# A change to a kernel

A Trainium2 kernel in raw Bass. Each change is traced through the code before it is run; then its result is given, and at the end why.

## The inputs

From the reference program:

~~~python
D_MODEL = 1024
BATCH = 1
SEQ = 1024
DEPTH = 1
DEC_BATCH = 8
DEC_SEQ = 16
PAST_LEN = 512
CHUNK = 64
Q_BLOCK = 128
N_HEADS = 8
QK_NOPE = 64
QK_ROPE = 32
V_HEAD = 64
Q_LORA = 256
KV_LORA = 128
ROPE_THETA = 10000.0
MLA_SCALE = (QK_NOPE + QK_ROPE) ** -0.5
CONV_WIDTH = 512
CONV_K = 3
MIX_WIDTH = N_HEADS * V_HEAD + CONV_WIDTH
IN_WIDTH = Q_LORA + KV_LORA + QK_ROPE + 3 * CONV_WIDTH
SPLITS = [Q_LORA, Q_LORA + KV_LORA, Q_LORA + KV_LORA + QK_ROPE,
          Q_LORA + KV_LORA + QK_ROPE + CONV_WIDTH, Q_LORA + KV_LORA + QK_ROPE + 2 * CONV_WIDTH]
N_MEM = 256
X_HEADS = 4
X_HEAD_DIM = D_MODEL // X_HEADS
X_SCALE = X_HEAD_DIM ** -0.5
N_GROUPS = 4
EXPERTS_PER_GROUP = 8
N_EXPERTS = N_GROUPS * EXPERTS_PER_GROUP
TOP_K = 2
D_EXPERT = 512
MOE_BLOCK = 128
ALPHA = (2 * DEPTH) ** 0.25
BETA = (8 * DEPTH) ** -0.25
LN_EPS = 1e-5
RMS_EPS = 1e-6
kernel_name = "hybrid_mla_shortconv_hiermoe_stream_step"
~~~

The reference program's inputs, by name, type and shape:

~~~text
x_prompt: float32 [1, 1024, 1024]
x_sample: float32 [8, 16, 1024]
cache_kv_latent: float32 [1, 8, 512, 128]
cache_k_rope: float32 [1, 8, 512, 32]
cache_conv: float32 [1, 8, 2, 512]
cache_mem_k: float32 [1, 8, 256, 4, 256]
cache_mem_v: float32 [1, 8, 256, 4, 256]
mem_prompt: float32 [1, 256, 1024]
w_in: float32 [1, 1024, 1952]
q_norm_g: float32 [1, 256]
kv_norm_g: float32 [1, 128]
w_uq: float32 [1, 256, 768]
w_ukv: float32 [1, 128, 1024]
conv_w: float32 [1, 3, 512]
w_out: float32 [1, 1024, 1024]
ln1_g: float32 [1, 1024]
ln1_b: float32 [1, 1024]
w_xq: float32 [1, 1024, 1024]
w_xk: float32 [1, 1024, 1024]
w_xv: float32 [1, 1024, 1024]
w_xo: float32 [1, 1024, 1024]
ln2_g: float32 [1, 1024]
ln2_b: float32 [1, 1024]
w_router_group: float32 [1, 1024, 4]
b_router_group: float32 [1, 4]
w_router_expert: float32 [1, 1024, 32]
b_router_expert: float32 [1, 4, 8]
w_exp_gate: float32 [1, 32, 1024, 512]
w_exp_up: float32 [1, 32, 1024, 512]
w_exp_down: float32 [1, 32, 512, 1024]
ln3_g: float32 [1, 1024]
ln3_b: float32 [1, 1024]
~~~

## The kernel

This version passes the check below. Parts that the changes do not touch are left out, as marked.

~~~python
import concourse.bass as bass
from concourse import mybir
from contextlib import ExitStack, contextmanager
def consts_table():
    import numpy as np
    p = np.arange(128)
    ident = np.eye(128, dtype=np.float32)
    tri = (p[:, None] < p[None, :]).astype(np.float32)
    ones = np.ones((128, 128), np.float32)
    half = 16
    inv = (np.float32(10000.0) ** (-np.arange(half, dtype=np.float32) / np.float32(half))).astype(np.float32)
    rope = np.zeros((128, 9, 64), np.float32)
# ... lines 13 to 21 left out
class Count:
    def __init__(self, name):
        self.name, self.fixed, self.local, self.turn = name, 0, 0, None
    def next(self, by=1):
        self.local += by
        return by
    def value(self):
        own = self.fixed + self.local
        return own if self.turn is None else own + self.turn[0] * self.turn[1]
# ... lines 31 to 36 left out
def encoder_layer_kernel(nc, A, O):
    f32, f32r, i32, u32 = mybir.dt.float32, mybir.dt.float32r, mybir.dt.int32, mybir.dt.uint32
    ALU, ACT, AX = mybir.AluOpType, mybir.ActivationFunctionType, mybir.AxisListType
    ds = bass.ds
    P, D, NT, PT = 128, 1024, 9, 8
    NB, ROWS, PAST = 8, 16, 512
    H, DN, DR, DV = 8, 64, 32, 64
    HW = DN + DR
    QL, KL, CW = 256, 128, 512
    INW = QL + KL + DR + 3 * CW
    XH, XD, MEM = 4, 256, 256
# ... lines 48 to 50 left out
    MLA_SCALE, X_SCALE = float(HW) ** -0.5, float(XD) ** -0.5
# ... lines 52 to 54 left out
    FAR = -1e30
# ... lines 56 to 73 left out
    def by_rows(name):
        return A[name].rearrange("l (k p) n -> p (l k) n", p=P)
# ... lines 76 to 89 left out
    with ctx:
        def sb(name, shape, dt=f32):
            return ctx.enter_context(nc.sbuf_tensor(name, shape, dt))[tuple(slice(None) for _ in shape)]
        def sem(name):
            return ctx.enter_context(nc.semaphore(name))
        tables = sb("tables", [P, 3 * P + NT * 64 + P + 2 * NT])
        ident, tri, ones = (tables[:, i * P:(i + 1) * P] for i in range(3))
# ... lines 97 to 127 left out
        ARENA, ROUNDED = 47872, 30720
# ... lines 129 to 132 left out
        LOWS, LAST_LOW = 39168 + 2 * D, 7 * 2 * INW + INW
        x_low = []
# ... lines 135 to 139 left out
        rounded = sb("rounded", [P, ROUNDED], f32r)
        beside = sb("beside", [P, ARENA - ROUNDED])
        mixTs = beside[:, 46336 - ROUNDED:46336 - ROUNDED + 4 * P].rearrange("p (k c) -> p k c", k=4)
        def area(at, *dims):
            n = 1
            for d in dims:
                n *= d
            assert at + n <= ARENA, (at, dims)
            got, names = arena[:, at:at + n], "abc"[:len(dims)]
            if len(dims) == 1:
                return got
            return got.rearrange(f"p ({' '.join(names)}) -> p {' '.join(names)}",
                                 **{c: d for c, d in zip(names, dims)})
        def pair(at, *dims):
            n = 1
# ... lines 155 to 168 stand in the diff
        mem, memT, memk = area(37120, 2, D), area(39168, 2, KT, P), area(41216, 2, D)
        memv_first, memkT_first = area(39168, 2, D), area(37120, KT, MEM)
        w_xk, w_xv = area(15616, KT, D), area(23808, KT, D)
        def high(c):
            return rounded[:, c * 2 * D:c * 2 * D + D]
        def low(c):
            return rounded[:, c * 2 * D + D:(c + 1) * 2 * D]
        w_in_high = [rounded[:, k * 2 * INW:k * 2 * INW + INW] for k in range(KT)]
        w_in_low = [rounded[:, k * 2 * INW + INW:(k + 1) * 2 * INW] for k in range(KT - 1)] + [w_in_last]
# ... lines 178 to 197 stand in the diff
        wq_raw = [(ring[k % 6], *((0, 112) if k < 6 else (k - 5, 32))) for k in range(KT)]
        wo_raw = [(ring[k % 4], *((3, 80) if k < 4 else (k - 4, (128, 48, 48, 96)[k - 4]))) for k in range(KT)]
        rows_hi, rows_lo = ([rounded[:, 20480 + u * 2048 + half * D:20480 + u * 2048 + half * D + D] for u in (0, 1)] for half in (0, 1))
        x1T = rounded[:, 20480:24576].rearrange("p (u s k c) -> p s k u c", u=2, s=2, k=KT)
        gain1, shift1 = area(KEEP, D), area(KEEP + D, D)
        xr, res = pair(VAL, D), pair(VAL + 2048, D)
        cv0, cv1 = area(VAL + 8192, 4, CW), area(39168, 4, CW)
# ... lines 205 to 228 left out
        at = [36864]
# ... lines 230 to 243 left out
        at[0] = 47360
# ... lines 245 to 257 left out
        gain3, shift3 = area(WA + 9 * D, D), area(WA + 10 * D, D)
        yk = [area(WA + (11 + 2 * t) * D, 2, D) for t in range(NT)]
# ... lines 260 to 263 left out
        T = [ctx.enter_context(nc.psum_tensor(f"T{u}", [P, 1024], f32)) for u in (0, 1)]
# ... lines 265 to 275 stand in the diff
        sumsq_ready, rrms_ready, gates_ready = (sem(n) for n in ("sumsq_ready", "rrms_ready", "gates_ready"))
# ... lines 277 to 279 left out
        gb_out, lat_out, u_out, q_out = ([sem(f"{n}{u}") for u in (0, 1)] for n in ("gb_out", "lat_out", "u_out", "q_out"))
# ... lines 281 to 286 stand in the diff
        sq_in, sq_ps, sq_ready, wukT_ready = (sem(n) for n in ("sq_in", "sq_ps", "sq_ready", "wukT_ready"))
# ... lines 288 to 335 left out
        def _(sp):
            for u in (0, 1):
                sp.sem_inc(gb_out[u], 16)
                sp.sem_inc(lat_out[u], 32)
                sp.sem_inc(u_out[u], 16)
                sp.sem_inc(q_out[u], 16)
            sp.dma_start(ident, A["tables"][:, 0:P]).then_inc(mem_in, 16)
# ... lines 343 to 349 stand in the diff
            load_w_in(0)
            load_w_in(1)
            sp.dma_start(tables[:, P:], A["tables"][:, P:]).then_inc(consts_in, 16)
# ... lines 353 to 355 left out
            for dst, src in ((q_gain, A["q_norm_g"]), (kv_gain, A["kv_norm_g"]), (b_router[:, 0:NG], A["b_router_group"]),
                             (b_router[:, NG:], A["b_router_expert"].rearrange("l g e -> l (g e)"))):
                sp.dma_start(dst, src.to_broadcast([P, dst.shape[1]])).then_inc(consts_in, 16)
            sp.dma_start(w_router[:, :, 0:NG], by_rows("w_router_group")).then_inc(consts_in, 16)
            sp.dma_start(w_router[:, :, NG:], by_rows("w_router_expert")).then_inc(consts_in, 16)
# ... lines 361 to 364 left out
            sp.dma_start(mem_k_out, memk).then_inc(mem_out, 16)
# ... lines 366 to 371 stand in the diff
            sp.dma_start(memkT_dram, memkT_first.rearrange("p k c -> p (k c)")).then_inc(mem_out, 16)
            sp.wait_ge(mem_ps, 8)
# ... lines 374 to 380 stand in the diff
                for t, u, n in tiles:
                    sp.wait_ge(gates_ready, t + 1)
                    sp.dma_start(gb_dram[ds(t * P, P), :], gbs[u]).then_inc(gb_out[u], 16)
                for t, u, n in tiles:
                    sp.wait_ge(norm_done, t + 1)
                    sp.dma_start(tokens(lat_p, lat_s, t), ckvn[u]).then_inc(lat_out[u], 16)
                    sp.dma_start(tokens(kr_p, kr_s, t), krpad[u][:, DN:]).then_inc(lat_out[u], 16)
                for t, u, n in tiles:
                    sp.wait_ge(u_ready, t + 1)
                    if isinstance(t, int) and t == PT:
                        for b in range(NB):
                            sp.dma_start(us_dram[b, 2:, :], us[u][b * ROWS:(b + 1) * ROWS, :]).then_inc(edge_out, 16)
                        sp.sem_inc(u_out[u], 16)
                    else:
                        sp.dma_start(u_dram[ds(t * P + 2, P), :], us[u]).then_inc(u_out[u], 16)
                for t, u, n in tiles:
                    sp.wait_ge(q_turned, t + 1)
                    sp.dma_start(q_dram[ds(t * P, P), :], qrow[u]).then_inc(q_out[u], 16)
            with sp.Fori(0, 3) as j:
                for t, u, n in two(j):
                    sp.wait_ge(xT_ps, t + 1)
                    sp.dma_start(x_a[u], x_p[ds((t + 2) * P, P), :]).then_inc(x_in[u], 16)
                store_rows(two(j))
            sp.wait_ge(xT_ps, 7)
# ... lines 405 to 418 stand in the diff
                sp.wait_ge(lat_out[u], 32 + 32 * uses)
                sp.wait_ge(u_out[u], 16 + 16 * uses)
                sp.wait_ge(gb_out[u], 16 + 16 * uses)
            sp.wait_ge(conv_ps, NT)
# ... lines 423 to 431 stand in the diff
                sp.dma_start(w_out_raw[k], w_out_rows[:, k, :]).then_inc(win_lo_in, 16)
            sp.dma_start(q_s, q_dram[PT * P:, :].rearrange("p (h c) -> p h c", h=H)).then_inc(sq_in, 16)
            sp.dma_start(lat_all, cache_lat).then_inc(cache_in[0], 16)
            sp.dma_start(lat_new[0:ROWS, :, :], lat_s.rearrange("(b r) c -> r b c", r=ROWS)).then_inc(sq_in, 16)
            sp.wait_ge(edge_out, 16 * (2 + NB))
            sp.dma_start(conv_p, u_dram[PT * P:PT * P + 2, :]).then_inc(edge_out, 16)
# ... lines 438 to 444 stand in the diff
                w = (t + 1) % 2
# ... lines 446 to 466 left out
            for dst, name in ((gain1, "ln1_g"), (shift1, "ln1_b")):
                sp.dma_start(dst, A[name].to_broadcast([P, D])).then_inc(ln_in, 16)
# ... lines 469 to 491 left out
            sp.dma_start(gain2, A["ln2_g"].to_broadcast([P, D])).then_inc(ln_in, 16)
# ... lines 493 to 542 left out
            def load_down(e):
                sp.dma_start(w_raw[2], w_down[ds(e, 1), :, :, :].rearrange("e p k n -> p (e k n)")).then_inc(raw_in[2], 16)
# ... lines 545 to 566 left out
            sp.dma_start(gain3, A["ln3_g"].to_broadcast([P, D])).then_inc(ln_in, 16)
            sp.dma_start(shift3, A["ln3_b"].to_broadcast([P, D])).then_inc(ln_in, 16)
# ... lines 569 to 577 left out
            sp.wait_ge(edge_out, 16 * (4 + NB))
# ... lines 579 to 583 left out
        def _(pe):
            pe.sem_inc(ctx_ps, 2)
# ... lines 586 to 602 left out
            for k in range(KT):
                if k % 2 == 0:
                    pe.wait_ge(ring_in[k // 2], 16)
                for c in (0, 1):
# ... lines 607 to 613 stand in the diff
                transposes(out, memk[:, c, :], KT).then_inc(mem_ps, 1)
# ... lines 615 to 620 left out
            pe.wait_ge(mem_dve, 3)
# ... lines 622 to 628 stand in the diff
                    if u == 1:
                        pe.wait_ge(mem_act, 4)
                    for x, parts in ((x_high[u], (w_in_high, w_in_low)), (x_low[u], (w_in_high,))):
                        if x is x_low[u]:
# ... lines 633 to 641 left out
                for t, u, n in tiles:
# ... lines 643 to 649 left out
                    got.then_inc(conv_ps, 1)
                for t, u, n in tiles:
# ... lines 652 to 654 left out
                    nc.tensor.transpose(M[u][0:HW, 3 * P:4 * P], krpad[u], ident).then_inc(cT_ps, 1)
                for t, u, n in tiles:
                    pe.wait_ge(cqT_ready, t + 1)
                    pe.wait_ge(u_ready, t + 1)
                    for dst, c in ((M[u][:, 512:896], 0), (T[u][:, 0:384], 384)):
                        for k in (0, 1):
                            got = nc.tensor.matmul(dst, cqT[u][:, k, :], w_uq[:, k, c:c + 384], start=(k == 0), stop=(k == 1))
# ... lines 662 to 665 left out
            project(two(PT // 2 - 1))
# ... lines 667 to 677 stand in the diff
                dst = (T[0], M[0])[half]
                for i in range(4):
# ... lines 680 to 700 stand in the diff
                i = ORDER[n]
                pe.wait_ge(pT_ready, g + 2)
                pe.wait_ge(o_done, g + 1)
                o = M[1][:, (n % 2) * 512:(n % 2) * 512 + DV]
# ... lines 705 to 720 stand in the diff
                h, n = divmod(g, PT)
                pe.wait_ge(exp_done, g + 3)
# ... lines 723 to 734 stand in the diff
                    turn_queries(h + 1, 1)
# ... lines 736 to 740 left out
            for h in range(H):
                got = nc.tensor.transpose(M[0][0:HW, h * P:(h + 1) * P], q_s[:, h, :], ident)
            got.then_inc(sq_ps, 1)
            for h in range(H):
                got = nc.tensor.transpose(T[0][0:DN, h * P:(h + 1) * P], w_ukv[:, h, 0:DN], ident)
            got.then_inc(sq_ps, 1)
            pe.wait_ge(sq_ready, 1)
            pe.wait_ge(wukT_ready, 1)
# ... lines 749 to 755 stand in the diff
                for c in range(4):
                    nc.tensor.transpose(T[1][:, c * P:(c + 1) * P], lat_all[:, b, c * P:(c + 1) * P], ident)
                for c in range(4):
                    at = (4 * b + c) * DR
                    got = nc.tensor.transpose(T[1][0:HW, 512 + c * P:512 + (c + 1) * P], kr_all[:, at:at + HW], ident)
                got.then_inc(latb_ps, 1)
            def cache_scores(b):
# ... lines 763 to 769 left out
                nc.tensor.matmul(M[u][:, 0:PAST], q_rope, krTb[u][0:HW, :], start=False, stop=True).then_inc(sb_ps, 1)
            def turn_probs_of(b):
# ... lines 772 to 775 left out
                nc.tensor.transpose(T[0][0:ROWS, 512:512 + P], p_b[b % 2][:, PAST:], ident).then_inc(pTb_ps, 1)
            def weigh_cache(b):
# ... lines 778 to 781 left out
                nc.tensor.matmul(M[u][:, 0:P], lat_new[0:ROWS, b, :], pT_b[u][0:ROWS, 4, :], start=False, stop=True).then_inc(ctx_ps, 1)
# ... lines 783 to 799 left out
            pe.wait_ge(ctx_done, 2 + NB)
# ... lines 801 to 1147 left out
        def _(act):
            act.sem_inc(q_rows, 2)
            act.sem_inc(exp_done, 2)
# ... lines 1151 to 1172 left out
            def project(tiles):
# ... lines 1174 to 1180 left out
                for t, u, n in tiles:
                    act.wait_ge(conv_ps, t + 1)
                    act.wait_ge(u_out[u], 16 * n + 16)
                    nc.scalar.copy(us[u], T[u][:, 512:1024]).then_inc(gates_ready, 1)
                for t, u, n in tiles:
                    act.wait_ge(cT_ps, t + 1)
                    nc.scalar.copy(cqT[u].rearrange("p k c -> p (k c)"), M[u][:, 0:2 * P]).then_inc(cqT_ready, 1)
# ... lines 1188 to 1196 stand in the diff
                    nc.scalar.copy(qrow[u][:, 0:384], M[u][:, 512:896])
# ... lines 1198 to 1205 left out
            for u, uses in ((0, 5), (1, 4)):
                act.wait_ge(q_out[u], 16 + 16 * uses)
                act.wait_ge(lat_out[u], 32 + 32 * uses)
                act.wait_ge(u_out[u], 16 + 16 * uses)
# ... lines 1210 to 1229 stand in the diff
            act.wait_ge(sq_ps, 1)
            nc.scalar.mul(qTs[0:HW], M[0][0:HW, :].rearrange("p (h b r) -> p b h r", h=H, b=NB), MLA_SCALE).then_inc(sq_ready, 1)
            def turn_cache(b):
# ... lines 1233 to 1237 left out
                nc.scalar.copy(krTb[u][DN:HW, :], T[1][DN:HW, 512:1024]).then_inc(latb_ready, 1)
            def probs_turned(b):
                act.wait_ge(pTb_ps, b + 1)
                nc.scalar.copy(pT_b[b % 2][:, 0:4, :].rearrange("p c q -> p (c q)"), T[0][:, 0:512])
                nc.scalar.copy(pT_b[b % 2][0:ROWS, 4, :], T[0][0:ROWS, 512:512 + P]).then_inc(pTb_ready, 1)
            turn_cache(0)
            act.wait_ge(sq_ps, 3)
            nc.scalar.copy(qabs, M[1][:, :].rearrange("p (h b r) -> p b h r", h=H, b=NB)).then_inc(sq_ready, 1)
            turn_cache(1)
            act.wait_ge(win_lo_in, 16 + 16 * KT)
# ... lines 1248 to 1261 left out
            for t in range(NT):
# ... lines 1263 to 1268 left out
                if t == 5:
                    act.wait_ge(conv_ready, PT - 1)
                    for b in range(NB):
                        for k in range(3):
                            nc.scalar.dma_start(cv1[b * ROWS:(b + 1) * ROWS, k, :], us_dram[b, k:k + ROWS, :]).then_inc(conv_in[1], 16)
# ... lines 1274 to 1290 left out
            def queries(j, heads):
                for h in heads:
                    act.wait_ge(qT_ps, 2 * H + 4 * j + h + 1)
                    nc.scalar.mul(qxT_p[:, 2 * h:2 * h + 2, :].rearrange("p c q -> p (c q)"), T[h // 2][:, (h % 2) * 512:(h % 2 + 1) * 512],
                                  X_SCALE).then_inc(qT_ready, 1)
# ... lines 1296 to 1474 left out
        def _(dve):
            step = Count("dve")
            dve.sem_inc(o_done, 2)
            dve.sem_inc(pT_ready, 1)
            dve.sem_inc(ctx_done, 2)
            dve.sem_inc(logits_done, 2)
            def take_low(out, x, highs):
                return nc.vector.tensor_tensor(out, x, highs.bitcast(f32), ALU.subtract)
            def split_w_in(chunks):
                for k in chunks:
                    dve.wait_ge(w_high, k + 1)
                    take_low(w_in_low[k], w_in_raw[k % 3][0], w_in_high[k]).then_inc(w_low, 1)
            def turn_x(tiles):
                for t, u, n in tiles:
                    dve.wait_ge(xT_ready, t + 1)
                    take_low(x_low[u], T[u][:, :], x_high[u]).then_inc(xT_low, 1)
# ... lines 1491 to 1499 left out
            dve.wait_ge(mem_out, 16)
# ... lines 1501 to 1507 stand in the diff
                msin = rope[:, ds(t, 1), DR:DR + half].to_broadcast([P, heads, half])
                sin = rope[:, ds(t, 1), DR + half:].to_broadcast([P, heads, half])
                a, b = rot
                nc.vector.tensor_tensor(a, x, cos, ALU.mult)
                nc.vector.tensor_tensor(b[:, :, 0:half], x[:, :, half:], msin, ALU.mult)
                nc.vector.tensor_tensor(b[:, :, half:], x[:, :, 0:half], sin, ALU.mult).then_inc(dve_step, step.next())
                dve.wait_ge(dve_step, step.value())
                return a, b
            def project(tiles):
                for t, u, n in tiles:
                    dve.wait_ge(rrms_ready, t + 1)
# ... lines 1519 to 1522 left out
                    nc.vector.tensor_tensor(krpad[u][:, DN:].rearrange("p (h c) -> p h c", h=1), a, b, ALU.add).then_inc(norm_done, 1)
                for t, u, n in tiles:
# ... lines 1525 to 1530 stand in the diff
                    nc.vector.tensor_tensor(x, a, b, ALU.add).then_inc(q_turned, 1)
            with dve.Fori(0, PT // 2 - 1) as j, step.loop(j, 4, PT // 2 - 1):
                project(two(j))
                turn_x(two(j + 1))
# ... lines 1535 to 1548 stand in the diff
                s = g % 2
# ... lines 1550 to 1557 stand in the diff
                h, n = divmod(g, PT)
                s, i = n % 2, ORDER[n]
                dve.wait_ge(pT_ps, g + 1)
                nc.vector.tensor_copy(prT[s][:, 0:i + 1, :].rearrange("p i c -> p (i c)"), M[0][:, 0:(i + 1) * P]).then_inc(pT_ready, 1)
# ... lines 1562 to 1572 stand in the diff
            scale_rows(PT * H - 1)
            dve.wait_ge(sq_ps, 2)
            nc.vector.tensor_copy(wukT[0:DN, :, :].rearrange("p h c -> p (h c)"), T[0][0:DN, :]).then_inc(wukT_ready, 1)
            dve.wait_ge(sq_ready, 2)
            def cache_context(b):
                dve.wait_ge(ctx_ps, b + 3)
                nc.vector.tensor_copy(ctxT[:, :, b * ROWS:(b + 1) * ROWS], M[b % 2][:, 0:P].rearrange("p (h r) -> p h r", h=H)).then_inc(ctx_done, 1)
            for b in range(NB):
                u = b % 2
                dve.wait_ge(sb_ps, b + 1)
                nc.vector.tensor_reduce(negmax[u][:, 0:1], M[u][:, 0:PAST + ROWS], AX.X, ALU.max, negate=True).then_inc(sb_negmax, 1)
                dve.wait_ge(sb_exp, b + 1)
                nc.vector.reciprocal(rinv[u][:, 0:1], rsum[u][:, 0:1]).then_inc(dve_step, step.next())
                dve.wait_ge(dve_step, step.value())
                nc.vector.tensor_scalar(p_b[u], p_b[u], rinv[u][:, 0:1], None, ALU.mult).then_inc(sb_p, 1)
# ... lines 1588 to 1590 left out
                take_low(low(b), w_out_raw[b], high(b)).then_inc(w_low, 1)
            cache_context(NB - 1)
            dve.wait_ge(consts_in, 16 * 11)
            def add_rows(n, u, x, r):
# ... lines 1595 to 1597 left out
                nc.vector.bn_stats(stats[u][:, 6:12], r[u][:, 512:]).then_inc(dve_step, step.next())
                dve.wait_ge(dve_step, step.value())
                dve.sem_inc(waited, 1)
                nc.vector.bn_aggr(moments[u][:, :], stats[u][:, :]).then_inc(var_ready, 1)
            def norm_rows(n, u, x, r, gain, shift):
                dve.wait_ge(var_ready, n + 1)
                nc.vector.scalar_tensor_tensor(r[u], r[u], moments[u][:, 0:1], gain, ALU.subtract, ALU.mult).then_inc(dve_step, step.next())
                dve.wait_ge(dve_step, step.value())
                dve.wait_ge(rstd_ready, n + 1)
                return nc.vector.scalar_tensor_tensor(x[u], r[u], rstd[u][:, 0:1], shift, ALU.mult, ALU.add)
            def mix_low(t):
                u = t % 2
                dve.wait_ge(rows_high, t + 1)
                if t < PT:
                    take_low(rows_lo[u], T[u][:, :], rows_hi[u]).then_inc(rows_low, 1)
                else:
                    take_low(rows_lo[u][:, 0:512], mixTs.rearrange("p k c -> p (k c)"), rows_hi[u][:, 0:512])
                    take_low(rows_lo[u][:, 512:], T[u][:, 512:], rows_hi[u][:, 512:]).then_inc(rows_low, 1)
# ... lines 1616 to 1628 left out
            def turn_x1(t, n):
                dve.wait_ge(rows_high, NT + n + 1)
                take_low(x1T[:, 1, :, t % 2, :], T[t % 2 if t > 1 else 1 - t][:, :].rearrange("p (k c) -> p k c", k=KT), x1T[:, 0, :, t % 2, :]).then_inc(rows_low, 1)
            for k in range(KT):
                dve.wait_ge(w_high, 2 * KT + k + 1)
                take_low(low(k), wq_raw[k][0], high(k)).then_inc(w_low, 1)
# ... lines 1635 to 1883 left out
            def centre_gain(p):
                u, t = p % 2, SEQ[p]
                then(nc.vector.tensor_scalar(meanof[u], moments[u][:, 0:1], -1.0 / D, None, ALU.mult))
                nc.vector.scalar_tensor_tensor(yk[t][:, 1, :], xl[t], meanof[u], M[0][:, :], ALU.add, ALU.mult).then_inc(dve_step, step.next())
# ... lines 1888 to 1904 left out
            dve.wait_ge(dve_step, step.value())
# ... lines 1906 to 1910 left out
        def _(pool):
            step = Count("pool")
            nc.gpsimd.memset(minus_half[:, :], -0.5)
# ... lines 1914 to 1921 stand in the diff
                pool.wait_ge(pool_step, step.value())
                return nc.gpsimd.tensor_tensor(out, x, minus_half[:, 0:x.shape[1]], ALU.pow)
            def latents(tiles):
                for t, u, n in tiles:
                    pool.wait_ge(sumsq_ready, t + 1)
                    inverse_root(rrms[u][:, :], sumsq[u][:, :], RMS_EPS).then_inc(rrms_ready, 1)
# ... lines 1928 to 1939 stand in the diff
                cv = (cv0, cv1)[w]
                pool.wait_ge(conv_in[w], 64 * (t // 2 + 1) if t < PT else 64 * 4 + 16 * (3 * NB + 1))
# ... lines 1942 to 1946 left out
                got.then_inc(pool_step, step.next())
                pool.wait_ge(pool_step, step.value())
                nc.gpsimd.tensor_tensor(out, cv[:, 0, :], cv[:, 1, :], ALU.add).then_inc(pool_step, step.next())
                pool.wait_ge(pool_step, step.value())
                nc.gpsimd.tensor_tensor(out, out, cv[:, 2, :], ALU.add).then_inc(pool_step, step.next())
                pool.wait_ge(pool_step, step.value())
# ... lines 1953 to 1963 left out
            def out_low(t):
                pool.wait_ge(rows_high, 2 * NT + t + 1)
                nc.gpsimd.tensor_tensor(rows_lo[t % 2], oT[:, t, :, :].rearrange("p k c -> p (k c)"), rows_hi[t % 2].bitcast(f32),
                                        ALU.subtract).then_inc(o_low, 1)
# ... lines 1968 to 1980 left out
            def gather(column, u):
                pool.sem_inc(waited, 1)
# ... lines 1983 to 1985 left out
            def scatter(b, column, u):
                pool.wait_ge(ye_rows, b + 1)
                pool.sem_inc(waited, 1)
# ... lines 1989 to 2034 left out
def kernel(**inputs):
# ... lines 2036 to 2046 left out
    ins["tables"] = nc.dram_tensor("in_tables", arrays["in_tables"].shape, _mybir.dt.float32, kind="ExternalInput").ap()
# ... lines 2048 to 2052 left out
~~~

## The check

Each version is built for the chip and then run in the instruction-level simulator with its race detector on. The run must end, and the outputs must be finite and agree with the reference within bounds. A version can fail by a data race, a semaphore race, a deadlock, NaN or inf, wrong values, a read of memory that it has not written, or a refusal by the build. The simulator fills memory that was never written with NaN and refuses most reads of bytes that still belong to an earlier tile.

## Change 1, to the kernel above

~~~diff
--- before.py
+++ after.py
@@ -155,14 +155,21 @@
             for d in dims:
                 n *= d
             return [area(at + u * n, *dims) for u in (0, 1)]
+        def aside(at, *dims):
+            n = 1
+            for d in dims:
+                n *= d
+            got, names = beside[:, at - ROUNDED:at - ROUNDED + n], "abc"[:len(dims)]
+            return got if len(dims) == 1 else got.rearrange(f"p ({' '.join(names)}) -> p {' '.join(names)}",
+                                                            **{c: d for c, d in zip(names, dims)})
         WA, KEEP = 0, 3 * KT * D
         memkT = area(KEEP + 2304, KT, MEM)
         memv = area(KEEP + 4352, 2, D)
         ATT = KEEP + 6400
         attn = area(KEEP + 2304, PT, H * DV)
-        w_ukv = area(31232, H, DN + DV)
-        latT = area(32256, NT * P)
-        krTs = area(33408, P)
+        w_ukv = aside(31232, H, DN + DV)
+        latT = aside(32256, NT * P)
+        krTs = aside(33408, P)
         VAL = ATT + 4096
         value = area(VAL, PT, H * DV)
         WORK = VAL + 4096
@@ -178,20 +185,24 @@
         w_in_raw = [(beside[:, at - ROUNDED:at - ROUNDED + INW], slot) for at, slot in ((43648, 0), (45600, 1), (32000, 2))]
         assert LOWS == WORK + 2 * D
         w_uq, x_a, qrow, cqT = area(33536, 2, H * HW), pair(35072, D), pair(37120, H * HW), pair(38656, 2, P)
-        kT, gbs, us = pair(WORK, D), pair(40192, CW), pair(46720, CW)
+        krT, gbs, us = aside(WORK, D), pair(40192, CW), pair(46720, CW)
         q_gain, kv_gain = area(43264, QL), area(43264 + QL, KL)
         rot_q = [(area(o, H, DR), area(o + H * DR, H, DR)) for o in (43648, 44160)]
         cqn, ckvn, krpad, sq_junk = pair(44672, QL), pair(45184, KL), pair(45440, HW), area(45632, QL)
         rot_k = [(area(o, 1, DR), area(o + DR, 1, DR)) for o in (45888, 45952)]
-        qh, wk = pair(WA + 16384, PT, HW), pair(WA + 17920, DN)
-        q_first, wk_first = area(LOWS + D, PT, HW), area(LOWS + D + PT * HW, DN)
-        qT, pr, prT = pair(WORK + 2048, D), pair(WORK + 4096, D), pair(WORK + 6144, PT, P)
+        qh, q_first = pair(WA + 16384, PT, HW), area(LOWS + D, PT, HW)
+        pr, prT = pair(WORK + 4096, D), pair(WORK + 6144, PT, P)
+        kT_hi, kT_lo, qT_hi, qT_lo = ([rounded[:, at + u * D:at + (u + 1) * D] for u in (0, 1)] for at in (0, 2 * D, 4 * D, 6 * D))
+        SEEN = HW + PT
+        latT_hi, latT_lo = (rounded[:, at:at + PT * P] for at in (KEEP, KEEP + D))
+        wv_hi, wv_lo = (rounded[:, at:at + H * DV] for at in (KEEP + 2304, KEEP + 2304 + H * DV))
+        wk_hi, wk_lo = (x_low[0][:, at:at + H * DN] for at in (0, H * DN))
         kr_all = area(WA + 16384, DN + NB * 4 * DR)
         lat_all, lat_new = area(WA + 18048, NB, 4 * KL), area(WA + 22144, NB, KL)
         q_s, pT_b = area(WA + 23168, H, HW), pair(WA + 23168, 5, P)
-        wukT, ctxT = area(VAL, H, P), area(VAL + 2048, H, P)
-        qabs, qTs = area(VAL + 1024, NB, H, ROWS), area(VAL + 3072, NB, H, ROWS)
-        latTb, krTb, p_b = pair(32256, PAST), pair(41216, PAST), [area(at, PAST + ROWS) for at in (WA + 17472, 42240)]
+        wukT, ctxT = aside(VAL, H, P), aside(VAL + 2048, H, P)
+        qabs, qTs = aside(VAL + 1024, NB, H, ROWS), aside(VAL + 3072, NB, H, ROWS)
+        latTb, krTb, p_b = [aside(32256 + u * PAST, PAST) for u in (0, 1)], [aside(41216 + u * PAST, PAST) for u in (0, 1)], [area(at, PAST + ROWS) for at in (WA + 17472, 42240)]
         w_out_raw = [below[:, 8192 + k * D:8192 + (k + 1) * D] for k in range(KT)]
         ring = [below[:, at:at + D] for at in (16384, 17408, 18432, 19456)]
         ring += [beside[:, at - ROUNDED:at - ROUNDED + D] for at in (41216, 42240)]
@@ -265,11 +276,11 @@
         M = [ctx.enter_context(nc.psum_tensor(f"M{u}", [P, 1024], f32)) for u in (0, 1)]
         gate_ps = [M[0][:, 0:512], T[1][:, 512:1024]]
         consts_in, mem_in = sem("consts_in"), sem("mem_in")
-        wxv_in, win_lo_in, win_hi_in = sem("wxv_in"), sem("win_lo_in"), sem("win_hi_in")
+        win_lo_in, win_hi_in = sem("win_lo_in"), sem("win_hi_in")
         mem_ps, mem_act, mem_dve, mem_out = sem("mem_ps"), sem("mem_act"), sem("mem_dve"), sem("mem_out")
         dve_step, pool_step = sem("dve_step"), sem("pool_step")
         waited = sem("waited")
-        pads_zero = sem("pads_zero")
+        pads_ready = sem("pads_ready")
         x_in = [sem(f"x_in{u}") for u in (0, 1)]
         xT_ps, xT_ready = sem("xT_ps"), sem("xT_ready")
         latent_ps, conv_ps = sem("latent_ps"), sem("conv_ps")
@@ -281,6 +292,7 @@
         edge_out = sem("edge_out")
         value_ps, value_ready = sem("value_ps"), sem("value_ready")
         head_in = [sem(f"head_in{u}") for u in (0, 1)]
+        att_high = sem("att_high")
         qT_ps, kT_ps, qT_ready, kT_ready = (sem(n) for n in ("qT_ps", "kT_ps", "qT_ready", "kT_ready"))
         s_ps, negmax_ready, exp_done, pT_ps, pT_ready, o_ps, o_done = (
             sem(n) for n in ("s_ps", "negmax_ready", "exp_done", "pT_ps", "pT_ready", "o_ps", "o_done"))
@@ -343,7 +355,7 @@
             sp.dma_start(mem, mem_rows).then_inc(mem_in, 16)
             for q in range(4):
                 sp.dma_start(w_xk[:, 2 * q:2 * q + 2, :], by_rows("w_xk")[:, 2 * q:2 * q + 2, :]).then_inc(ring_in[q], 16)
-            sp.dma_start(w_xv, by_rows("w_xv")).then_inc(wxv_in, 16)
+            sp.dma_start(w_xv, by_rows("w_xv")).then_inc(win_hi_in, 16)
             def load_w_in(k):
                 raw, slot = w_in_raw[k % 3]
                 sp.dma_start(raw, w_in_rows[:, k, :]).then_inc(raw_in[slot], 16)
@@ -366,6 +378,7 @@
             sp.wait_ge(w_low, 5)
             load_w_in(7)
             sp.wait_ge(w_low, 6)
+            sp.wait_ge(win_hi_in, 16)
             sp.dma_start(w_uq, by_rows("w_uq")).then_inc(win_hi_in, 16)
             sp.wait_ge(mem_out, 16)
             sp.wait_ge(mem_dve, 4)
@@ -374,7 +387,7 @@
             sp.dma_start(w_ukv, A["w_ukv"].rearrange("l p (h c) -> p (l h) c", h=H)).then_inc(win_lo_in, 16)
             sp.wait_ge(mem_act, 4)
             sp.dma_start(mem_v_out, memv_first).then_inc(mem_out, 16)
-            sp.wait_ge(pads_zero, 1)
+            sp.wait_ge(pads_ready, 1)
             sp.dma_start(u_dram[0:2, :], zero_row).then_inc(edge_out, 16)
             sp.dma_start(us_dram[:, 0:2, :], cache_conv).then_inc(edge_out, 16)
             def store_rows(tiles):
@@ -405,14 +418,12 @@
             sp.dma_start(x_a[0], x_s).then_inc(x_in[0], 16)
             store_rows(two(3))
             q_heads = q_dram[0:PT * P, :].rearrange("(i p) c -> p i c", p=P)
-            w_ukv_cols = A["w_ukv"].rearrange("l p c -> (l p) c")
-            def load_head(h, q, w):
+            def load_head(h, q):
                 sp.dma_start(q, q_heads[:, :, h * HW:(h + 1) * HW]).then_inc(head_in[h % 2], 16)
-                sp.dma_start(w, w_ukv_cols[:, h * (DN + DV):h * (DN + DV) + DN]).then_inc(head_in[h % 2], 16)
             for u in (0, 1):
                 sp.wait_ge(q_out[u], 16 + 16 * 4)
             sp.wait_ge(conv_ps, PT)
-            load_head(0, q_first, wk_first)
+            load_head(0, q_first)
             store_rows(LAST_TILE)
             for u, uses in ((0, 5), (1, 4)):
                 sp.wait_ge(q_out[u], 16 + 16 * uses)
@@ -423,9 +434,9 @@
             sp.dma_start(shift2, A["ln2_b"].to_broadcast([P, D])).then_inc(consts_in, 16)
             for k in range(3):
                 sp.dma_start(conv_w[:, k, :], A["conv_w"][0, k:k + 1, :].to_broadcast([P, CW])).then_inc(consts_in, 16)
-            load_head(1, qh[1], wk[1])
-            sp.wait_ge(head_in[0], 32)
-            load_head(2, qh[0], wk[0])
+            load_head(1, qh[1])
+            sp.wait_ge(head_in[0], 16)
+            load_head(2, qh[0])
             sp.wait_ge(win_lo_in, 16)
             w_out_rows, w_xq_rows, w_xo_rows = by_rows("w_out"), by_rows("w_xq"), by_rows("w_xo")
             for k in range(KT):
@@ -438,7 +449,7 @@
             sp.dma_start(conv_s, us_dram[:, ROWS:, :]).then_inc(edge_out, 16)
             for h in range(3, H):
                 sp.wait_ge(kT_ps, 2 * (h - 2) + 2)
-                load_head(h, qh[h % 2], wk[h % 2])
+                load_head(h, qh[h % 2])
             sp.wait_ge(kT_ps, 2 * H)
             sp.dma_start(kr_all[:, DN:].rearrange("p (b c) -> p b c", b=NB), cache_kr).then_inc(cache_in[1], 16)
             def load_conv(t):
@@ -607,7 +618,7 @@
                     for c0, c1 in BOTH:
                         got = nc.tensor.matmul(M[c][:, c0:c1], memT[:, c, k, :], w_xk[:, k, c0:c1], start=(k == 0), stop=(k == KT - 1))
             got.then_inc(mem_ps, 2)
-            pe.wait_ge(wxv_in, 16)
+            pe.wait_ge(win_hi_in, 16)
             product(T[0], memT[:, 0, :, :], w_xv, BOTH).then_inc(mem_ps, 1)
             pe.wait_ge(mem_dve, 2)
             for c, out in ((0, T[1]), (1, M[0])):
@@ -622,7 +633,7 @@
             turn_x(two(0))
             product(M[1], memT[:, 1, :, :], w_xv, BOTH).then_inc(mem_ps, 1)
             pe.wait_ge(mem_dve, 4)
-            pe.wait_ge(win_hi_in, 16)
+            pe.wait_ge(win_hi_in, 32)
             def project(tiles):
                 for t, u, n in tiles:
                     pe.wait_ge(xT_ready, t + 1)
@@ -667,11 +678,14 @@
             turn_x(LAST_TILE)
             project(LAST_TILE)
             pe.wait_ge(q_rows, 2 + NT)
-            pe.wait_ge(win_lo_in, 16)
+            pe.wait_ge(att_high, 2)
+            pe.wait_ge(kT_ready, 2)
             for c, dst in enumerate((T[0], T[1], M[0], M[1])):
                 for i in (0, 1):
-                    got = nc.tensor.matmul(dst[:, i * 512:(i + 1) * 512], latT[:, (2 * c + i) * P:(2 * c + i + 1) * P],
-                                           w_ukv[:, :, DN:], start=True, stop=True)
+                    tile = slice((2 * c + i) * P, (2 * c + i + 1) * P)
+                    nc.tensor.matmul(dst[:, i * 512:(i + 1) * 512], latT_hi[:, tile], wv_hi, start=True, stop=False)
+                    nc.tensor.matmul(dst[:, i * 512:(i + 1) * 512], latT_hi[:, tile], wv_lo, start=False, stop=False)
+                    got = nc.tensor.matmul(dst[:, i * 512:(i + 1) * 512], latT_lo[:, tile], wv_hi, start=False, stop=True)
                 got.then_inc(value_ps, 1)
             def turn_queries(h, half):
                 q = qh[h % 2] if h else q_first
@@ -680,21 +694,26 @@
                     got = nc.tensor.transpose(dst[0:HW, 512 + i * P:512 + (i + 1) * P], q[:, 4 * half + i, :], ident)
                 got.then_inc(qT_ps, 1)
             def keys(h, c):
-                nc.tensor.matmul(T[1][0:DN, 512:], wk[h % 2] if h else wk_first, latT[:, c * 512:(c + 1) * 512], start=True, stop=True).then_inc(kT_ps, 1)
+                out, head, rows = T[1][0:DN, 512:], slice(h * DN, (h + 1) * DN), slice(c * 512, (c + 1) * 512)
+                nc.tensor.matmul(out, wk_hi[:, head], latT_hi[:, rows], start=True, stop=False)
+                nc.tensor.matmul(out, wk_hi[:, head], latT_lo[:, rows], start=False, stop=False)
+                nc.tensor.matmul(out, wk_lo[:, head], latT_hi[:, rows], start=False, stop=True).then_inc(kT_ps, 1)
             def scores(g):
                 h, n = divmod(g, PT)
                 u, i = h % 2, ORDER[n]
                 pe.wait_ge(exp_done, g + 1)
                 if n == 0:
                     pe.wait_ge(qT_ready, 2 * h + 1)
-                    pe.wait_ge(kT_ready, 2 * h + 1)
+                    pe.wait_ge(kT_ready, 4 + 2 * h + 1)
                 if n == 1:
                     pe.wait_ge(qT_ready, 2 * h + 2)
-                    pe.wait_ge(kT_ready, 2 * h + 2)
+                    pe.wait_ge(kT_ready, 4 + 2 * h + 2)
+                q = slice(i * P, (i + 1) * P)
                 for c in range(0, (i + 1) * P, 512):
                     c1 = min(c + 512, (i + 1) * P)
-                    got = nc.tensor.matmul(T[n % 2][:, c:c1], qT[u][0:HW, i * P:(i + 1) * P], kT[u][0:HW, c:c1],
-                                           start=True, stop=True)
+                    nc.tensor.matmul(T[n % 2][:, c:c1], qT_hi[u][0:SEEN, q], kT_hi[u][0:SEEN, c:c1], start=True, stop=False)
+                    nc.tensor.matmul(T[n % 2][:, c:c1], qT_hi[u][0:HW, q], kT_lo[u][0:HW, c:c1], start=False, stop=False)
+                    got = nc.tensor.matmul(T[n % 2][:, c:c1], qT_lo[u][0:HW, q], kT_hi[u][0:HW, c:c1], start=False, stop=True)
                 got.then_inc(s_ps, 1)
             def weigh_values(g):
                 h, n = divmod(g, PT)
@@ -705,16 +724,21 @@
                 for c in range(i + 1):
                     got = nc.tensor.matmul(o, prT[n % 2][:, c, :], value[:, c, h * DV:(h + 1) * DV], start=(c == 0), stop=(c == i))
                 got.then_inc(o_ps, 1)
-            pe.wait_ge(head_in[0], 32)
+            pe.wait_ge(head_in[0], 16)
             pe.wait_ge(value_ready, 1)
             turn_queries(0, 0)
+            pe.wait_ge(att_high, 3)
+            pe.wait_ge(kT_ready, 3)
             pe.wait_ge(value_ready, 2)
             keys(0, 0)
             pe.wait_ge(value_ready, 3)
             turn_queries(0, 1)
-            pe.wait_ge(kT_ready, 1)
+            pe.wait_ge(kT_ready, 4 + 1)
             keys(0, 1)
             pe.wait_ge(value_ready, 4)
+            pe.wait_ge(att_high, 4)
+            pe.wait_ge(kT_ready, 4)
+            pe.wait_ge(pads_ready, 3)
             scores(0)
             scores(1)
             for g in range(PT * H):
@@ -723,12 +747,12 @@
                 pe.wait_ge(pT_ready, g + 1)
                 transposes(M[0], pr[n % 2], ORDER[n] + 1).then_inc(pT_ps, 1)
                 if n == 6 and h + 1 < H:
-                    pe.wait_ge(kT_ready, 2 * (h + 1) + 1)
+                    pe.wait_ge(kT_ready, 4 + 2 * (h + 1) + 1)
                     keys(h + 1, 1)
                 if g + 2 < PT * H:
                     scores(g + 2)
                 if n == 4 and h + 1 < H:
-                    pe.wait_ge(head_in[(h + 1) % 2], 32 * ((h + 1) // 2) + 32)
+                    pe.wait_ge(head_in[(h + 1) % 2], 16 * ((h + 1) // 2) + 16)
                     keys(h + 1, 0)
                 if n == 5 and h + 1 < H:
                     turn_queries(h + 1, 0)
@@ -749,7 +773,7 @@
             pe.wait_ge(o_done, 2 + PT * H)
             pe.wait_ge(cache_in[0], 16)
             pe.wait_ge(cache_in[1], 16)
-            pe.wait_ge(pads_zero, 2)
+            pe.wait_ge(pads_ready, 4)
             def turn_cache(b):
                 if b > 0:
                     pe.wait_ge(latb_ready, b)
@@ -1188,9 +1212,15 @@
                     if isinstance(t, int) and t == PT:
                         nc.scalar.copy(latT[:, PT * P:], M[u][:, 2 * P:3 * P])
                         nc.scalar.copy(krTs[0:HW, :], M[u][0:HW, 3 * P:4 * P])
+                        act.wait_ge(conv_ps, NT)
+                        nc.scalar.copy(latT_hi, latT[:, 0:PT * P]).then_inc(att_high, 1)
+                        act.wait_ge(win_lo_in, 16)
+                        nc.scalar.copy(wv_hi.rearrange("p (h c) -> p h c", h=H), w_ukv[:, :, DN:]).then_inc(att_high, 1)
+                        nc.scalar.copy(wk_hi.rearrange("p (h c) -> p h c", h=H), w_ukv[:, :, 0:DN]).then_inc(att_high, 1)
+                        nc.scalar.copy(kT_hi[0][DN:HW, :], krT[DN:HW, :]).then_inc(att_high, 1)
                     else:
                         nc.scalar.copy(latT[:, ds(t * P, P)], M[u][:, 2 * P:3 * P])
-                        nc.scalar.copy(kT[0][DN:HW, ds(t * P, P)], M[u][DN:HW, 3 * P:4 * P])
+                        nc.scalar.copy(krT[DN:HW, ds(t * P, P)], M[u][DN:HW, 3 * P:4 * P])
                 for t, u, n in tiles:
                     act.wait_ge(q_ps, t + 1)
                     act.wait_ge(q_out[u], 16 * n + 16)
@@ -1210,20 +1240,29 @@
                 act.wait_ge(gb_out[u], 16 + 16 * uses)
             act.wait_ge(edge_out, 16 * (2 + NB))
             act.wait_ge(q_rows, 2 + NT)
-            nc.scalar.copy(kT[1][DN:HW, :], kT[0][DN:HW, :])
             for c, src in enumerate((T[0], T[1], M[0], M[1])):
                 act.wait_ge(value_ps, c + 1)
                 nc.scalar.copy(value[:, 2 * c:2 * c + 2, :].rearrange("p i c -> p (i c)"), src[:, :]).then_inc(value_ready, 1)
             def queries_scaled(h):
                 for half, src in enumerate((T[0], M[0])):
                     act.wait_ge(qT_ps, 2 * h + half + 1)
-                    nc.scalar.mul(qT[h % 2][0:HW, half * 512:half * 512 + 512], src[0:HW, 512:], MLA_SCALE).then_inc(qT_ready, 1)
+                    nc.scalar.mul(qT_hi[h % 2][0:HW, half * 512:half * 512 + 512], src[0:HW, 512:], MLA_SCALE).then_inc(att_high, 1)
+            def keys_high(h, c):
+                act.wait_ge(kT_ps, 2 * h + c + 1)
+                nc.scalar.copy(kT_hi[h % 2][0:DN, c * 512:(c + 1) * 512], T[1][0:DN, 512:]).then_inc(att_high, 1)
+            act.wait_ge(qT_ps, 1)
+            keys_high(0, 0)
             queries_scaled(0)
+            keys_high(0, 1)
             for g in range(PT * H):
                 h, n = divmod(g, PT)
                 w = (ORDER[n] + 1) * P
+                if n == 6 and h + 1 < H:
+                    keys_high(h + 1, 0)
                 if n == 7 and h + 1 < H:
                     queries_scaled(h + 1)
+                if n == 0 and h > 0:
+                    keys_high(h, 1)
                 act.wait_ge(negmax_ready, g + 1)
                 nc.scalar.activation(pr[n % 2][:, 0:w], T[n % 2][:, 0:w], ACT.Exp, bias=negmax[n % 2][:, 0:1],
                                      scale=1.0, accum_out=rsum[n % 2][:, 0:1]).then_inc(exp_done, 1)
@@ -1501,7 +1540,7 @@
             turn_x(two(0))
             split_w_in(range(5, KT))
             dve.wait_ge(consts_in, 16 * 7)
-            dve.wait_ge(pads_zero, 1)
+            dve.wait_ge(pads_ready, 1)
             def turn_rows(t, x, heads, rot):
                 half = DR // 2
                 cos = rope[:, ds(t, 1), 0:DR].to_broadcast([P, heads, DR])
@@ -1525,6 +1564,12 @@
                     dve.wait_ge(gates_ready, t + 1)
                     nc.vector.tensor_tensor(us[u], T[u][:, 0:CW], us[u], ALU.mult).then_inc(u_ready, 1)
                 for t, u, n in tiles:
+                    if isinstance(t, int) and t == PT:
+                        dve.wait_ge(att_high, 1)
+                        take_low(latT_lo, latT[:, 0:PT * P], latT_hi).then_inc(kT_ready, 1)
+                        dve.wait_ge(att_high, 2)
+                        take_low(wv_lo.rearrange("p (h c) -> p h c", h=H), w_ukv[:, :, DN:], wv_hi.rearrange("p (h c) -> p h c", h=H)).then_inc(kT_ready, 1)
+                for t, u, n in tiles:
                     dve.wait_ge(q_rows, t + 3)
                     x = qrow[u].rearrange("p (h c) -> p h c", h=H)[:, :, DN:]
                     a, b = turn_rows(t, x, H, rot_q[u])
@@ -1535,14 +1580,23 @@
             project(two(PT // 2 - 1))
             turn_x(LAST_TILE)
             project(LAST_TILE)
-            def keys_out(h, c):
-                dve.wait_ge(kT_ps, 2 * h + c + 1)
-                nc.vector.tensor_copy(kT[h % 2][0:DN, c * 512:(c + 1) * 512], T[1][0:DN, 512:]).then_inc(kT_ready, 1)
+            dve.wait_ge(att_high, 3)
+            take_low(wk_lo.rearrange("p (h c) -> p h c", h=H), w_ukv[:, :, 0:DN], wk_hi.rearrange("p (h c) -> p h c", h=H)).then_inc(kT_ready, 1)
+            dve.wait_ge(att_high, 4)
+            take_low(kT_lo[0][DN:HW, :], krT[DN:HW, :], kT_hi[0][DN:HW, :]).then_inc(kT_ready, 1)
+            def keys_low(h, c):
+                dve.wait_ge(att_high, 4 + 4 * h + 3 * c + 1)
+                cols = slice(c * 512, (c + 1) * 512)
+                take_low(kT_lo[h % 2][0:DN, cols], T[1][0:DN, 512:], kT_hi[h % 2][0:DN, cols]).then_inc(kT_ready, 1)
+            def queries_low(h):
+                for half, src in enumerate((T[0], M[0])):
+                    dve.wait_ge(att_high, 4 + 4 * h + half + 2)
+                    cols = slice(half * 512, (half + 1) * 512)
+                    nc.vector.scalar_tensor_tensor(qT_lo[h % 2][0:HW, cols], src[0:HW, 512:], MLA_SCALE, qT_hi[h % 2][0:HW, cols].bitcast(f32),
+                                                   ALU.mult, ALU.subtract).then_inc(qT_ready, 1)
             def row_max(g):
                 s, w = g % 2, (ORDER[g % PT] + 1) * P
                 dve.wait_ge(s_ps, g + 1)
-                nc.vector.memset(T[s][0:64, w - 64:w], FAR).then_inc(dve_step, step.next())
-                dve.wait_ge(dve_step, step.value())
                 nc.vector.tensor_reduce(negmax[s][:, 0:1], T[s][:, 0:w], AX.X, ALU.max, negate=True).then_inc(negmax_ready, 1)
             def scale_rows(g):
                 h, n = divmod(g, PT)
@@ -1550,8 +1604,9 @@
                 dve.wait_ge(o_ps, g + 1)
                 nc.vector.tensor_scalar(attn[:, ORDER[n], h * DV:(h + 1) * DV], M[1][:, s * 512:s * 512 + DV], rinv[s][:, 0:1],
                                         None, ALU.mult).then_inc(o_done, 1)
-            keys_out(0, 0)
-            keys_out(0, 1)
+            keys_low(0, 0)
+            queries_low(0)
+            keys_low(0, 1)
             row_max(0)
             row_max(1)
             for g in range(PT * H):
@@ -1562,11 +1617,12 @@
                 dve.wait_ge(o_done, g + 1)
                 nc.vector.reciprocal(rinv[s][:, 0:1], rsum[s][:, 0:1]).then_inc(dve_step, step.next())
                 if n == 6 and h + 1 < H:
-                    keys_out(h + 1, 1)
+                    queries_low(h + 1)
+                    keys_low(h + 1, 1)
                 if g + 2 < PT * H:
                     row_max(g + 2)
                 if n == 4 and h + 1 < H:
-                    keys_out(h + 1, 0)
+                    keys_low(h + 1, 0)
                 if g > 0:
                     scale_rows(g - 1)
             dve.wait_ge(dve_step, step.value())
@@ -1914,8 +1970,8 @@
             nc.gpsimd.memset(zero_row[:, :], 0.0)
             pool.wait_ge(w_low, KT)
             nc.gpsimd.memset(krpad[0][:, 0:DN], 0.0)
-            nc.gpsimd.memset(krpad[1][:, 0:DN], 0.0).then_inc(pads_zero, 1)
-            pool.wait_ge(pads_zero, 1)
+            nc.gpsimd.memset(krpad[1][:, 0:DN], 0.0).then_inc(pads_ready, 1)
+            pool.wait_ge(pads_ready, 1)
             def inverse_root(out, x, eps):
                 pool.sem_inc(waited, 1)
                 nc.gpsimd.tensor_scalar(x, x, eps, None, ALU.add).then_inc(pool_step, step.next())
@@ -1928,12 +1984,27 @@
             with pool.Fori(0, PT // 2) as j, step.loop(j, 2, PT // 2):
                 latents(two(j))
             latents(LAST_TILE)
+            pool.wait_ge(conv_ps, NT)
+            pool.wait_ge(rrms_ready, NT)
+            own = ident[HW:SEEN, HW:SEEN].unsqueeze(2).to_broadcast([PT, PT, 64])
+            for u in (0, 1):
+                q_side, k_side = (x[u][HW:SEEN, :].rearrange("p (t s c) -> p t s c", t=PT, s=2) for x in (qT_hi, kT_hi))
+                for side, half, far in ((q_side, 0, 1.0), (k_side, 1, FAR)):
+                    nc.gpsimd.memset(side[:, :, 1 - half, :].bitcast(f32), 0.0).then_inc(pool_step, step.next())
+                    pool.wait_ge(pool_step, step.value())
+                    nc.gpsimd.tensor_scalar(side[:, :, half, :], own, far, None, ALU.mult).then_inc(pool_step, step.next())
+                    pool.wait_ge(pool_step, step.value())
+            pool.sem_inc(pads_ready, 1)
+            pool.wait_ge(att_high, 4)
+            nc.gpsimd.tensor_copy(kT_hi[1][DN:HW, :], krT[DN:HW, :]).then_inc(pool_step, step.next())
+            pool.wait_ge(pool_step, step.value())
+            nc.gpsimd.tensor_tensor(kT_lo[1][DN:HW, :], krT[DN:HW, :], kT_hi[1][DN:HW, :].bitcast(f32), ALU.subtract).then_inc(pads_ready, 1)
             pool.wait_ge(kT_ps, 2 * H)
             pool.wait_ge(o_done, 2 + PT * H)
             nc.gpsimd.memset(kr_all[:, 0:DN], 0.0)
             for u in (0, 1):
                 got = nc.gpsimd.memset(krTb[u][0:DN, :], 0.0)
-            got.then_inc(pads_zero, 1)
+            got.then_inc(pads_ready, 1)
             pool.wait_ge(consts_in, 16 * 11)
             def convolve(t):
                 w = (t + 1) % 2
~~~

### Trace

1. The hunks in order.
- `aside` gives plain `beside` views; `w_ukv`, `latT`, `krTs`, `krT`, `wukT`, `ctxT`, `qabs`, `qTs`, `latTb` and `krTb` move to it at their old addresses.
- New f32r halves: `kT_hi/kT_lo/qT_hi/qT_lo` at words 0 to 8192, `latT_hi/lo` at 24576 to 26624, `wv_hi/lo` at 26880 to 27904, `wk_hi/lo` inside `x_low[0]`.
- `wxv_in` folds into `win_hi_in`; `pads_zero` becomes `pads_ready`; `att_high` is new.
- SP: `load_head` loses its weight DMA, so `head_in` moves by 16.
- PE: three-term products for values, keys and scores; `kT_ready` is offset by 4.
- ACT: writes the high halves; `keys_high` is new.
- DVE: writes the low halves; `row_max` loses its memset and the wait after it.
- Pool: writes the mask rows 96 to 103 and the rope rows of head buffer 1.

2. `win_hi_in`: `w_xv` adds 16, SP waits 16 before `w_uq` adds 16, and PE waits 16 and later 32. No second DMA can help meet the first wait. `head_in[0]`: head 0 gives 16, SP waits 16 before head 2, and PE asks `16 * ((h + 1) // 2) + 16`, which is 32 for h+1=2. The counts fit.

3. Do the new f32r areas overwrite live bytes? KEEP is 24576 and the `w_in` halves fill the words below 31232. ACT does `act.wait_ge(conv_ps, NT)` before `latT_hi`, `wv_hi` and `wk_hi`, and Pool waits the same before the mask rows, so the printed input-projection products are finished. `gain1` and `shift1` later cover `latT_hi/lo`; their DMAs follow `sp.wait_ge(kT_ps, 2 * H)` on SP, after the last key product. `attn` covers `wv`, but its first write needs `o_ps`, which comes after the value products on PE. `krTb` covers `wk`, and its memset waits `kT_ps` 16.

4. `latT_hi` reads `latT` that ACT itself wrote for tiles 6 and 7 with no increment. Is that ordered? ACT's later turn of the last tile raises `xT_ready`, PE's `project(LAST_TILE)` waits for it, and `conv_ps` 9 returns to ACT. That wait closes it, given the FIFO queue of ScalarE.

5. Mask: `own` is `ident[96:104, 96:104]` broadcast to [8, 8, 64]. Partition 96+t holds 1 on the first 64 queries of tile t and FAR on the last 64 keys of tile t. Their product adds -1e30 exactly where `memset(T[s][0:64, w - 64:w], FAR)` wrote. Only the high-by-high term spans `SEEN`=104 rows. The start partitions are 96 and 64, and Pool touches only SBUF. PE waits `pads_ready` 3: first memset 1, `sem_inc` 2, rope low half 3.

6. `att_high` for head 0: four setup increments, key half 0 gives 5, queries 6 and 7, key half 1 gives 8. `keys_low` asks 4+4h+3c+1, so 5 and 8; `queries_low` asks 6 and 7. `kT_ready`: four setups, then 5 and 6; `scores` asks 5 at n=0 and 6 at n=1. The order fits. For h+1=1, ACT emits 9 at n=6, 10 and 11 at n=7, and 12 at the next n=0.

7. Deadlock? DVE at n=4 waits 9, after it has issued `row_max` for n=6. ACT reaches n=6 after the exp for n=5, whose maximum was issued at DVE n=3. DVE at n=6 waits 12, which needs the exp for n=7 (maximum issued at DVE n=5) and PE's `keys(1, 1)`, which needs `kT_ready` 7 from DVE n=4. No cycle. At n=7, PE's `scores` for the next head needs those DVE outputs, and they come.

8. PSUM: ACT and DVE both read `T[1][0:64, 512:]` and the query banks. Each DVE read waits the matching `att_high`, and PE's next key product waits `kT_ready`. Bank accesses stay apart.

9. The removed block in `row_max` was the memset with `.then_inc(dve_step, step.next())` and `dve.wait_ge(dve_step, step.value())`. That wait also covered the preceding `reciprocal(rinv[s])`, which increments `dve_step`. Is `rinv` still ordered before `scale_rows(g - 1)` reads it as a scalar pointer?
- Middle trip g=5: `dve.wait_ge(o_done, 6)` with the initial 2 means `scale_rows(3)` is complete; it was issued in iteration 4 after `reciprocal(4)`. Then `rinv` of g=4 is ready. At g=63, `o_done` 64 covers `reciprocal(62)` likewise, and the wait after the loop covers the last one.
- First trip g=1: `dve.wait_ge(o_done, 2)` is met by `dve.sem_inc(o_done, 2)` alone, because no `scale_rows` has run. `scale_rows(0)` reads `rinv[0]`, written by `reciprocal(0)` in iteration 0.

10. Could another wait close g=1? `pT_ps` 2 comes from `transposes` of g=1, which needs exp 1 and `pT_ready` 2, that is copy 0, issued before `reciprocal(0)`. `s_ps` 4 needs `exp_done` 4, so exp 1, whose maximum was taken before the loop. `o_ps` 1 needs `pT_ready` 2 and `o_done` 1 inside `weigh_values(0)`. None reaches an instruction issued after `reciprocal(0)`. The first such signal is `negmax_ready` 3 from `row_max(2)`, feeding exp 2, which these waits do not ask for. The call site of `weigh_values` is left out; its printed waits carry no such dependency.

11. Does queue order suffice on DVE? The Trainium skill's VectorE page says the drain does not make a same-engine read after write safe, and names a [P,1] scalar operand that comes back stale. It also says one intervening op removed the stale read in measurement; here `reciprocal(1)` and `row_max(3)` stand between. That softens the silicon effect but supplies no semaphore. The kernel itself puts a `dve_step` wait between every printed reciprocal and its use, for example before `p_b`.

12. Weighing: counts, addresses and the cycle check close. The open place is `rinv[0]` at g=1, a write and a read on VectorE with no wait linking them, met early in attention on every schedule. The expected result is a reported data race. The remaining doubt is whether the detector takes the intervening instructions as ordering, and where the unseen `weigh_values` call stands.

Verdict before the run: it fails with a data race (chance of passing: 27 in 100).

### Result

The version failed with a data race.

~~~text
RaceCondition: Single-core race (core 0)
READ(rinv0) without proper synchronization with prior op WRITE(rinv0) which is DVE instruction #132, but this READ is only synchronized with DVE instructions through #131.
Prior Instruction I-12164 : DVE Reciprocal wait:S[o_done]>=1 out=[dt.float32@rinv0_set:[[1, 128], [1, 1]]] in=[dt.float32@rsum0_set:[[1, 128], [1, 1]]]  update:S[dve_step]++1
Current Instruction I-12174 : DVE TensorScalarPtr wait:S[o_ps]>=1 out=[dt.float32@arena_set+27904:[[47872, 128], [1, 64]]] in=[dt.float32@M1_set:[[1024, 128], [1, 64]], dt.float32@rinv0_set:[[1, 128], [1, 1]]] op0=AluOpType.mult reverse0=False op1=AluOpType.bypass reverse1=False apply_transpose=False is_tensor_scalar_addr=False is_scalar_tensor_tensor=False is_tensor_tensor_scan=False negate_second_output=False  update:S[o_done]++1
~~~

## Trying a fix

Steps 9 to 11 found this. DVE #132 is `reciprocal(0)`, the write of rinv0 behind `o_done` 1; the reader, with `o_ps` 1, is `scale_rows(0)` at g=1, synchronized only through #131. It needs a `dve_step` wait before the scaling, whose pointer scalar is the only reader.

~~~diff
--- before.py
+++ after.py
@@ -1625,4 +1625,5 @@
                     keys_low(h + 1, 0)
                 if g > 0:
+                    dve.wait_ge(dve_step, step.value())
                     scale_rows(g - 1)
             dve.wait_ge(dve_step, step.value())
~~~

At g=1 the new wait counts both `reciprocal(0)` and `reciprocal(1)`, so `rinv[0]` is complete before its read, and later trips are covered alike. All counted increments come from earlier DVE instructions, so neither a cycle nor a new count arises, and no storage is added. The remaining risk is a second fault hidden behind the early stop: the mask rows, split products or later cache phase have not yet run. Chance of passing: 77 in 100.

The patched version passed the check.

The pass confirms that this one wait removes the reported race and that no further fault stops the check; the patched version was not run on a chip. It cures the fault with slightly more order than needed: it also waits for `reciprocal(g)`, whose buffer `scale_rows(g - 1)` does not read. "have not yet run" is false for mask rows and first split products: `scores(0)` preceded `o_ps` 1.

## Why change 1 failed

The rule comes from the message: a read of `rinv0` needs a wait that reaches its writer, and order through the instruction before the writer is not enough, even on one engine. Before the change the `dve_step` wait inside `row_max(2)` supplied it for `reciprocal(0)`. From g=2 on, `o_done` implies that `scale_rows(g-2)` finished, which was issued after `reciprocal(g-1)`, so only the first trip was open.

On a chip the Trainium skill's VectorE page says a stale [P,1] scalar was measured between consecutive ops and that one intervening DVE op removed it. Here `row_max(2)`, a `tensor_copy`, `reciprocal(1)` and `row_max(3)` intervene, so harm there is unlikely (not run).

The trace in hindsight. The deciding steps were 9 and 10, and both recount correctly.

Step 11 has one false statement and one incomplete list. "a `dve_step` wait between every printed reciprocal and its use" fails on the attention loop itself, where even the passing kernel had none between `reciprocal(62)` and `scale_rows(62)`, because `row_max(64)` is never called; `o_done` 64 covered it. And "`reciprocal(1)` and `row_max(3)` stand between" omits `row_max(2)` and the `tensor_copy` of g=1.

Step 3's "below 31232" and "`krTb` covers `wk`" rest on left-out layouts of `w_in_last` and `x_low`. Step 4 leans on partly omitted ACT and PE lines.

The result settles step 12's doubt: the detector does not accept intervening instructions as ordering. The patched version passed, so no other fault of the change shows in this check.

To carry over. When an edit removes an instruction together with its wait on a shared step counter, list every earlier increment that the wait covered. Then test the remaining waits on every kind of trip, above all the first ones, where initial semaphore credits can meet them without any work done.
